# A change to a kernel

A Trainium2 kernel in raw Bass. Each change is traced through the code before it is run; then its result is given, and at the end why.

## The inputs

From the reference program:

~~~python
D_MODEL = 1024
BATCH = 1
SEQ = 1024
DEPTH = 1
CHUNK = 64
Q_BLOCK = 128
CONV_WIDTH = 512
CONV_GROUPS = 8
CONV_K = 3
MLA_HEADS = 4
QK_NOPE = 128
QK_ROPE = 64
QK_HEAD = QK_NOPE + QK_ROPE
V_HEAD = 128
Q_LORA = 384
KV_LORA = 256
MLA_WIDTH = MLA_HEADS * V_HEAD
ROPE_THETA = 10000.0
MIX_WIDTH = CONV_WIDTH + MLA_WIDTH
IN_PROJ = 3 * CONV_WIDTH + Q_LORA + KV_LORA + QK_ROPE
N_EXPERTS = 32
TOP_K = 4
D_FF = 1024
SWIGLU_LIMIT = 7.0
SWIGLU_ALPHA = 1.702
EPS = 1e-6
kernel_name = "hymba_conv_mla_moe_streaming_block"
_drawn_inputs = setup_inputs
def setup_inputs(seed: int = 0) -> dict:
    key = jax.random.key(seed)
    ks = jax.random.split(key, 18)
    def nrm(k, shape, scale):
        return jax.random.normal(k, shape, jnp.float32) * scale
    def gain(k, shape):
        return 1.0 + 0.02 * jax.random.normal(k, shape, jnp.float32)
    L = DEPTH
    return {
        "x": nrm(ks[0], (BATCH, SEQ, D_MODEL), 1.0),
        "norm_mix": gain(ks[1], (L, D_MODEL)),
        "w_in": nrm(ks[2], (L, D_MODEL, IN_PROJ), D_MODEL ** -0.5),
        "conv_w": nrm(ks[3], (L, CONV_K, CONV_WIDTH), CONV_K ** -0.5),
        "q_norm": gain(ks[4], (L, Q_LORA)),
        "w_uq": nrm(ks[5], (L, Q_LORA, MLA_HEADS * QK_HEAD), Q_LORA ** -0.5),
        "kv_norm": gain(ks[6], (L, KV_LORA)),
        "w_ukv": nrm(ks[7], (L, KV_LORA, MLA_HEADS * (QK_NOPE + V_HEAD)), KV_LORA ** -0.5),
        "q_head_norm": gain(ks[8], (L, QK_HEAD)),
        "k_head_norm": gain(ks[9], (L, QK_HEAD)),
        "w_o": nrm(ks[10], (L, MIX_WIDTH, D_MODEL), MIX_WIDTH ** -0.5),
        "norm_ffn": gain(ks[11], (L, D_MODEL)),
        "w_router": nrm(ks[12], (L, D_MODEL, N_EXPERTS), D_MODEL ** -0.5),
        "b_router": nrm(ks[13], (L, N_EXPERTS), 0.01),
        "w_gate_up": nrm(ks[14], (L, N_EXPERTS, D_MODEL, 2 * D_FF), D_MODEL ** -0.5),
        "b_gate_up": nrm(ks[15], (L, N_EXPERTS, 2 * D_FF), 0.02),
        "w_down": nrm(ks[16], (L, N_EXPERTS, D_FF, D_MODEL), D_FF ** -0.5),
        "b_down": nrm(ks[17], (L, N_EXPERTS, D_MODEL), 0.02),
    }
def setup_inputs(seed=0):
    import zlib
    import numpy as np
    out = dict(_drawn_inputs(seed))
    spreads = {}
    factors = {'q_norm': 5.887,
     'kv_norm': 4.949,
     'q_head_norm': 7.746,
     'k_head_norm': 8.0,
     'b_gate_up': 16.595,
     'b_down': 19.199,
     'norm_ffn': 4.252,
     'b_router': 5.422}
    for name, (base, spread) in spreads.items():
        noise = np.random.default_rng([zlib.crc32(name.encode()), seed]).standard_normal(out[name].shape)
        drawn = base * np.exp(spread * noise) if base else spread * noise
        out[name] = __import__('jax').numpy.asarray(drawn.astype(out[name].dtype))
    for name, factor in factors.items():
        out[name] = (out[name] * factor).astype(out[name].dtype)
    return out
~~~

## The kernel

This version passes the check below. Parts that the changes do not touch are left out, as marked.

~~~python
from contextlib import ExitStack
import numpy as np
import concourse.bass as bass
from concourse import mybir
ALU = mybir.AluOpType
ACT = mybir.ActivationFunctionType
AX_X = mybir.AxisListType.X
F32 = mybir.dt.float32
BF16 = mybir.dt.bfloat16
I32 = mybir.dt.int32
U32 = mybir.dt.uint32
P = 128
SEQ, D = 1024, 1024
NT = SEQ // P
KD = D // P
CONV, TAPS = 512, 3
NF = CONV // P
HEADS, NOPE, ROPE, VH = 4, 128, 64, 128
# ... lines 19 to 25 left out
E, TOPK, FF = 32, 4, 1024
# ... lines 27 to 32 left out
SLOTS = 160
SLOTS_B = SLOTS - P
MAX_TILES = E + (SEQ * TOPK - E) // SLOTS
LEVELS = -(-SEQ // SLOTS)
TABLE = 64
WIDTHS = [P, (P + SLOTS) // 2, SLOTS]
PIECES = 12
PIECE = 2048
NC = FF // P
ROUTE = 6
def constants():
    tok = np.arange(SEQ, dtype=np.float32).reshape(NT, P)
    inv = (np.float32(THETA) ** (-np.arange(HALF, dtype=np.float32) / np.float32(HALF))).astype(np.float32)
    ang = (tok[:, :, None] * inv[None, None, :]).astype(np.float32)
    cos = np.cos(ang).astype(np.float32).transpose(1, 0, 2).reshape(P, NT * HALF)
    sin = np.sin(ang).astype(np.float32).transpose(1, 0, 2).reshape(P, NT * HALF)
    p = np.arange(P, dtype=np.float32)[:, None]
    parts = {
        "ident": np.eye(P, dtype=np.float32),
        "before": (p < np.arange(P, dtype=np.float32)[None, :]).astype(np.float32),
        "ones": np.ones((P, P), np.float32),
# ... lines 54 to 60 stand in the diff
        "tilebase": np.tile(np.arange(NT, dtype=np.float32) * P, (P, 1)),
        "eps": np.full((P, 1), EPS, np.float32),
    }
    at, where = 0, {}
    for name, a in parts.items():
        where[name] = (at, a.shape[1])
        at += a.shape[1]
# ... lines 68 to 94 stand in the diff
        body(i, False, False)
    body(NT - 1, False, True)
class Chain:
    def __init__(self, eng, sem, wait=None):
        self.wait, self.sem, self.base, self.n = wait or eng.wait_ge, sem, 0, 0
    def at(self, base):
        self.base, self.n = base, 0
    def link(self, ins):
        self.n += 1
        ins.then_inc(self.sem, 1)
        self.wait(self.sem, self.base + self.n)
def mid(ap, n):
    return ap.rearrange("p (o n) -> p o n", o=1).to_broadcast([ap.shape[0], n, ap.shape[1]])
def last(ap, n):
    return ap.rearrange("p (n o) -> p n o", o=1).to_broadcast([ap.shape[0], ap.shape[1], n])
def build(nc, I, out):
# ... lines 111 to 114 left out
    with ctx:
        def sb(name, shape, dt=F32):
            return ctx.enter_context(nc.sbuf_tensor(name, shape, dt))
        def sem(name):
            return ctx.enter_context(nc.semaphore(name))
        consts = sb("consts", [P, NCONST])
        K = {n: consts[:, a:a + w] for n, (a, w) in where.items()}
        ident, ones = K["ident"], K["ones"]
        cosT = K["cos"].rearrange("p (t n) -> p t n", t=NT)
        sinT = K["sin"].rearrange("p (t n) -> p t n", t=NT)
        nsinT = K["nsin"].rearrange("p (t n) -> p t n", t=NT)
        g_mix = sb("g_mix", [P, KD])
# ... lines 127 to 133 left out
        psum = ctx.enter_context(nc.psum_tensor("psum", [P, 8 * 512], F32))
        bank = [psum[:, b * 512:(b + 1) * 512] for b in range(8)]
# ... lines 136 to 147 left out
        def take(*dims):
            nonlocal o
            v = view(o, *dims)
            o += int(np.prod(dims))
            return v
# ... lines 153 to 155 left out
        xt, hn, hnT = take(D), take(D), take(KD, P)
        WIDE_END = o
# ... lines 158 to 184 left out
        RING_LOW = o
        LOW_SLOTS = (WIDE_END - RING_LOW) // PIECE
        slot_at = [RING_LOW + s * PIECE for s in range(LOW_SLOTS)]
        slot_at += [SMALL_END + s * PIECE for s in range(PIECES - LOW_SLOTS)]
# ... lines 189 to 200 left out
        xT, actT, outT = take(KD, SLOTS), take(NC, SLOTS), take(KD, SLOTS)
        rows_a, rows_b = take(D), take(D)
        g_c, u_c, sg, gs_t = take(2, SLOTS), take(2, SLOTS), take(2, SLOTS), take(SLOTS)
        u2_t = take(SLOTS)
        sel = take(NT, SLOTS // 2).rearrange("p t n -> p (t n)").bitcast(BF16).rearrange("p (t n) -> p t n", t=NT)
        route = take(NT * E * ROUTE // 2).bitcast(BF16).rearrange("p (t e c) -> p t e c", t=NT, e=E)
        rank = take(NT, E)
        off = take(NT + 1, E)
# ... lines 209 to 220 stand in the diff
        pick_a, pick_b, put_a, put_b = (take(1).bitcast(U32) for _ in range(4))
        ix_a, ix_b = take(ROUTE + 2), take(ROUTE + 2)
        res_t, part = take(NT, E), take(NT, E)
        assert o <= RING_LOW - 2 * NT * E, o
        hf_dram = nc.dram_tensor("normed_rows", (SEQ + SLOTS, D), F32, kind="Internal").ap()
        acc_dram = nc.dram_tensor("sum_rows", (SEQ + SLOTS, D), F32, kind="Internal").ap()
        x_rows = I["x"][0].rearrange("(t p) n -> t p n", p=P)
# ... lines 228 to 234 stand in the diff
        low_done, c_sq, c_std, c_rstd, c_ready = sem("low_done"), sem("c_sq"), sem("c_std"), sem("c_rstd"), sem("c_ready")
        c_turned, cT_ready = sem("c_turned"), sem("cT_ready")
        cx_done, u_ready, y_ready, b_done, conv_done = sem("cx_done"), sem("u_ready"), sem("y_ready"), sem("b_done"), sem("conv_done")
        q_proj, kv_proj, head_sq, v_ready = sem("q_proj"), sem("kv_proj"), sem("head_sq"), sem("v_ready")
        head_sum, head_std, head_rstd = sem("head_sum"), sem("head_std"), sem("head_rstd")
        q_normed, k_normed, k_rot_ready, q_rot_ready, kp_ready = (sem(n) for n in ("q_normed", "k_normed", "k_rot_ready", "q_rot_ready", "kp_ready"))
        qk_turned, qT_ready, kT_ready = sem("qk_turned"), sem("qT_ready"), sem("kT_ready")
        pool_chain, dve_chain = sem("pool_chain"), sem("dve_chain")
        w_o_in, w_r_in, row_in, bias_in = sem("w_o_in"), sem("w_r_in"), sem("row_in"), sem("bias_in")
        bias_turned, bias_ready = sem("bias_turned"), sem("bias_ready")
        s_done, s_max, exp_done = sem("s_done"), sem("s_max"), sem("exp_done")
        turn_a, turn_a_read, turn_b, turn_b_read = sem("turn_a"), sem("turn_a_read"), sem("turn_b"), sem("turn_b_read")
        pv_done, o_ready, wo_done, h_ready = sem("pv_done"), sem("o_ready"), sem("wo_done"), sem("h_ready")
        hx_in = [sem(f"hx_in{b}") for b in range(2)]
        h_sq, h_std, h_rstd, hf_ready = sem("h_sq"), sem("h_std"), sem("h_rstd"), sem("hf_ready")
        h_out, hf_out = sem("h_out"), sem("hf_out")
        rt_done, lg_read, top_ready, e_ready, gate_ready = (sem(n) for n in ("rt_done", "lg_read", "top_ready", "e_ready", "gate_ready"))
        zero_ready, zero_out = sem("zero_ready"), sem("zero_out")
# ... lines 253 to 260 stand in the diff
        down_done, outT_ready = sem("down_done"), sem("outT_ready")
        rows_turned, rows_ready, rows_free, scattered, final_out = (sem(n) for n in ("rows_turned", "rows_ready", "rows_free", "scattered", "final_out"))
        block = ctx.enter_context(nc.Block())
        steps = attention_steps()
        use_a, use_b = {}, {}
        for st in steps:
            kind, n = st
            if kind in ("TP", "OT", "HT"):
                use_a[st] = len(use_a) + 1
            if kind == "HT" or (kind == "TP" and n // HEADS >= 4):
                use_b[st] = len(use_b) + 1
        RT_H, halves = {}, 0
        for kind, n in steps:
            halves += kind == "WO"
            if kind == "RT":
# ... lines 276 to 284 stand in the diff
            sp.dma_start(gq_row[:], I["q_head_norm"].to_broadcast([P, QKH])).then_inc(small_in, 16)
            sp.dma_start(gk_row[:], I["k_head_norm"].to_broadcast([P, QKH])).then_inc(small_in, 16)
            for j in range(TAPS):
                sp.dma_start(taps[:, j, :], I["conv_w"][0, j].rearrange("(k p) -> p k", p=P), allow_slow_non_contiguous=True).then_inc(small_in, 16)
            sp.dma_start(w_in[:, :, CONV:3 * CONV], w_in_v[:, :, CONV:3 * CONV]).then_inc(w_cx_in, 16)
            sp.dma_start(w_in[:, :, 0:CONV], w_in_v[:, :, 0:CONV]).then_inc(w_b_in, 16)
            sp.dma_start(w_uq, I["w_uq"][0].rearrange("(k p) n -> p k n", p=P)).then_inc(w_uq_in, 16)
            sp.dma_start(w_ukv, I["w_ukv"][0].rearrange("(k p) n -> p k n", p=P)).then_inc(w_ukv_in, 16)
            def load_x(i, first, last_tile):
# ... lines 294 to 296 left out
                sp.dma_start(xt, x_rows[bass.ds(i + 1, 1)].rearrange("a p n -> (a p) n")).then_inc(x_in, 16)
# ... lines 298 to 304 left out
            sp.dma_start(bias_rows[0:E, 0:2 * FF], I["b_gate_up"][0]).then_inc(bias_in, 16)
            sp.dma_start(bias_rows[0:E, 2 * FF:], I["b_down"][0]).then_inc(bias_in, 16)
            sp.dma_start(br_row[0:1, :], I["b_router"]).then_inc(bias_in, 16)
            sp.dma_start(w_o, I["w_o"][0].rearrange("(k p) n -> p k n", p=P)).then_inc(w_o_in, 16)
            sp.dma_start(w_r, I["w_router"][0].rearrange("(k p) n -> p k n", p=P)).then_inc(w_r_in, 16)
# ... lines 310 to 316 stand in the diff
                    src = w_gu_v[bass.ds(e, 1), :, :, col:col + 256]
                    dst = w_gu[piece]
                else:
# ... lines 320 to 326 stand in the diff
                sp.dma_start(acc_dram[i * P:(i + 1) * P, :], h_sb[b]).then_inc(h_out, 16)
                sp.wait_ge(hf_ready, i + 1)
                sp.dma_start(hf_dram[i * P:(i + 1) * P, :], hf).then_inc(hf_out, 16)
                if i + 2 < NT:
                    sp.wait_ge(h_out, 16 * (i + 1))
                    sp.dma_start(h_sb[b], x_rows[i + 2]).then_inc(hx_in[b], 16)
# ... lines 333 to 340 stand in the diff
                    for piece in range(PIECES):
                        if piece < 8 and piece % 2 == 0:
# ... lines 343 to 349 stand in the diff
        @block.gpsimd
        def _(pool):
            g = nc.gpsimd
            def wait(sem, value):
                pool.wait_ge(sem, value)
                pool.sem_inc(pool_passed, 1)
            POOL_LINKS = 7
            ch = Chain(pool, pool_chain, wait)
            g.memset(u[:, :, 0:TAPS - 1], 0.0).then_inc(zero_ready, 1)
            def rotate(x, heads, i, dst, tmp):
# ... lines 360 to 362 left out
                d4 = dst.rearrange("p (h s n) -> p h s n", h=heads, s=2)
                g.tensor_tensor(t4[:, 0, :, 0, :], x4[:, :, 0, :], cs, ALU.mult)
                g.tensor_tensor(t4[:, 0, :, 1, :], x4[:, :, 1, :], cs, ALU.mult)
                g.tensor_tensor(t4[:, 1, :, 0, :], x4[:, :, 1, :], ns, ALU.mult)
# ... lines 367 to 373 stand in the diff
                if not first:
                    wait(k_rot_ready, i)
                    wait(q_rot_ready, i)
                kp3 = cn[:, QL + KVL:LOW].rearrange("p (h n) -> p h n", h=1)
                rotate(kp3, 1, i, kp_rot, kp_t).then_inc(kp_ready, 1)
                wait(u_ready, i + 1)
                if not first:
                    wait(conv_done, i)
                ch.link(g.tensor_tensor(conv_y, u[:, :, 0:P], last(taps[:, 0, :], P), ALU.mult))
                ch.link(g.tensor_tensor(conv_t, u[:, :, 1:P + 1], last(taps[:, 1, :], P), ALU.mult))
                ch.link(g.tensor_tensor(conv_y, conv_y, conv_t, ALU.add))
                ch.link(g.tensor_tensor(conv_t, u[:, :, 2:P + 2], last(taps[:, 2, :], P), ALU.mult))
                ch.link(g.tensor_copy(u[:, :, 0:TAPS - 1], u[:, :, P:P + TAPS - 1]))
                g.tensor_tensor(conv_y, conv_y, conv_t, ALU.add).then_inc(y_ready, 1)
                wait(q_normed, i * HEADS + HEADS)
                if not first:
                    wait(qk_turned, i)
                rotate(q_raw[:, :, NOPE:], HEADS, i, q_rot, rope_t).then_inc(q_rot_ready, 1)
            tiles(pool, body)
            wait(tables_ready, 1)
# ... lines 394 to 396 left out
            wait(zero_ready, 4)
# ... lines 398 to 400 left out
            wait(zero_out, 16 * 4)
            pool.sem_inc(rows_free, 1)
            def gather(col):
                g.tensor_copy(pick_a, row_a[:, bass.ds(col, 1)]).then_inc(pick_ready, 1)
                g.tensor_copy(pick_b[0:SLOTS_B, :], row_b[0:SLOTS_B, bass.ds(col, 1)]).then_inc(pick_ready, 1)
                wait(pick_ready, col * 2)
                g.indirect_dma_start(xg_a, None, hf_dram, bass.IndirectOffsetOnAxis(
                    ap=pick_a, axis=0)).then_inc(gathered, 16)
                g.indirect_dma_start(xg_b[0:SLOTS_B, :], None, hf_dram, bass.IndirectOffsetOnAxis(
                    ap=pick_b[0:SLOTS_B, :], axis=0)).then_inc(gathered, 16)
            def scatter(col):
                wait(rows_ready, col * 4 + 4)
                g.tensor_copy(put_a, row_a[:, bass.ds(col, 1)]).then_inc(put_ready, 1)
                g.tensor_copy(put_b[0:SLOTS_B, :], row_b[0:SLOTS_B, bass.ds(col, 1)]).then_inc(put_ready, 1)
                wait(put_ready, col * 2 + 2)
                g.indirect_dma_start(acc_dram, bass.IndirectOffsetOnAxis(ap=put_a, axis=0),
                                     rows_a, None, compute_op=ALU.add).then_inc(scattered, 16)
                g.indirect_dma_start(acc_dram, bass.IndirectOffsetOnAxis(ap=put_b[0:SLOTS_B, :], axis=0),
                                     rows_b[0:SLOTS_B, :], None, compute_op=ALU.add).then_inc(scattered, 16)
                wait(scattered, col * 32 + 32)
                pool.sem_inc(rows_free, 1)
            n_tiles = pool.value_load(n_i[0:1, 0:1], min_val=1, max_val=MAX_TILES)
            wait(h_out, 16 * NT)
            wait(hf_out, 16 * NT)
            wait(idx_ready, 4)
            gather(1)
            with pool.Fori(0, MAX_TILES) as t:
                with pool.If(t < n_tiles):
                    wait(idx_ready, t * 4 + 8)
                    wait(x_turned, t * 3 + 3)
                    wait(gathered, t * 32 + 32)
# ... lines 432 to 435 left out
        def _(act):
            A = nc.scalar.activation
            act.wait_ge(consts_in, 16)
# ... lines 439 to 443 left out
            def norm_x(j, first):
                act.wait_ge(x_in, j * 16 + 16)
                if not first:
                    act.wait_ge(hn_turned, j)
                A(hn, xt, ACT.Square, scale=1.0 / D ** 0.5, accum_out=ms_x).then_inc(x_sq, 1)
# ... lines 449 to 451 left out
                A(hn, xt, ACT.Copy, scale=rstd_x).then_inc(hn_ready, 1)
# ... lines 453 to 460 left out
            def body(i, first, last_tile):
# ... lines 462 to 490 left out
                for c in range(2):
                    src = kv[c].rearrange("p (h s n) -> p h s n", h=2, s=2)[:, :, 1, :]
                    dst = v_sb[:, bass.ds(i, 1), c * 256:(c + 1) * 256].rearrange("p a (h n) -> p (a h) n", h=2)
                    A(dst, src, ACT.Copy).then_inc(v_ready, 1)
# ... lines 495 to 503 left out
            for kind, n in steps:
                if kind == "S":
# ... lines 506 to 508 left out
                    if n >= 2:
                        act.wait_ge(turn_a, use_a[("TP", n - 2)])
                        if ("TP", n - 2) in use_b:
                            act.wait_ge(turn_b, use_b[("TP", n - 2)])
# ... lines 513 to 533 left out
                if kind == "WO" and n % 2:
                    i = n // 2
                    act.wait_ge(h_ready, n + 1)
                    if i:
                        act.wait_ge(turn_a, use_a[("HT", i - 1)])
                        act.wait_ge(turn_b, use_b[("HT", i - 1)])
# ... lines 540 to 546 left out
            act.wait_ge(tables_ready, 1)
            act.wait_ge(zero_ready, 4)
            act.sem_inc(outT_ready, 8)
# ... lines 550 to 578 left out
        def _(pe):
            mm, tr = nc.tensor.matmul, nc.tensor.transpose
            pe.wait_ge(consts_in, 16)
# ... lines 582 to 671 left out
            for kind, n in steps:
                if kind == "S":
# ... lines 674 to 677 left out
                    for c in range(0, (i + 1) * P, 512):
                        w = min(512, (i + 1) * P - c)
                        dst = bank[(n % 2) * 2 + c // 512][:, 0:w]
# ... lines 681 to 684 left out
                if kind in ("TP", "OT", "HT"):
# ... lines 686 to 688 left out
                    if kind == "TP":
                        pe.wait_ge(exp_done, n + 1)
                        src = [prob[n % 2][:, k * P:(k + 1) * P] for k in range(n // HEADS + 1)]
                    if kind == "OT":
                        pe.wait_ge(o_ready, HEADS * (n + 1))
                        src = [o_sb[:, k * P:(k + 1) * P] for k in range(HEADS)]
                    if kind == "HT":
                        pe.wait_ge(hf_ready, n + 1)
                        src = [hf[:, k * P:(k + 1) * P] for k in range(KD)]
                    for k, s in enumerate(src[0:4]):
                        ins = tr(bank[4][:, k * P:(k + 1) * P], s, ident)
                    ins.then_inc(turn_a, 1)
                    if len(src) > 4:
# ... lines 702 to 704 left out
                        for k, s in enumerate(src[4:]):
                            ins = tr(bank[5][:, k * P:(k + 1) * P], s, ident)
                        ins.then_inc(turn_b, 1)
                if kind == "PV":
                    i, h = n // HEADS, n % HEADS
                    pe.wait_ge(turn_a_read, use_a[("TP", n)])
                    if n:
                        pe.wait_ge(o_ready, n)
                    for k in range(i + 1):
                        if k == 4:
                            pe.wait_ge(turn_b_read, use_b[("TP", n)])
                        ins = mm(bank[6][:, h * VH:(h + 1) * VH], probT[n % 2][:, k, :],
                                 v_sb[:, k, h * VH:(h + 1) * VH], start=(k == 0), stop=(k == i))
                    ins.then_inc(pv_done, 1)
                if kind == "WO":
                    i, c = n // 2, n % 2
                    if n == 0:
                        pe.wait_ge(w_o_in, 16)
                    if c == 0:
                        pe.wait_ge(turn_a_read, use_a[("OT", i)])
                        if i > 1:
                            pe.wait_ge(lg_read, i - 1)
                    if n:
                        pe.wait_ge(h_ready, n)
                    for k in range(2 * NF):
                        lhs = convT[:, k, i * P:(i + 1) * P] if k < NF else attnT[:, k - NF, :]
                        ins = mm(bank[7], lhs, w_o[:, k, c * 512:(c + 1) * 512], start=(k == 0), stop=(k == 2 * NF - 1))
                    ins.then_inc(wo_done, 1)
                if kind == "RT":
                    pe.wait_ge(turn_a_read, use_a[("HT", n)])
                    pe.wait_ge(turn_b_read, use_b[("HT", n)])
                    pe.wait_ge(w_r_in, 16)
                    pe.wait_ge(h_ready, RT_H[n])
                    if n:
                        pe.wait_ge(lg_read, n)
                    for k in range(KD):
                        mm(bank[7][:, 0:E], hfT[:, k, :], w_r[:, k, :], start=(k == 0), stop=False)
                    mm(bank[7][:, 0:E], ones[0:1, :], br_row[0:1, :], start=False, stop=True).then_inc(rt_done, 1)
            pe.wait_ge(gate_ready, NT)
# ... lines 744 to 749 stand in the diff
                for c0, cn_, dst in ((0, P, bank[7][:, 496:496 + ROUTE]),
                                     (P, SLOTS_B, bank[7][0:SLOTS_B, 504:504 + ROUTE])):
                    for k in range(NT):
                        rhs = route[:, k, bass.ds(e, 1), :].rearrange("p a c -> p (a c)")
                        ins = mm(dst, sel[:, k, c0:c0 + cn_], rhs, start=(k == 0), stop=(k == NT - 1))
                ins.then_inc(idx_done, 1)
            def turn_x(t):
                pe.wait_ge(gathered, t * 32 + 32)
                for k in range(KD):
                    bk, col = bank[5 + k // 3], (k % 3) * SLOTS
                    tr(bk[:, col:col + P], xg_a[:, k * P:(k + 1) * P], ident)
                    ins = tr(bk[:, col + P:col + SLOTS], xg_b[0:SLOTS_B, k * P:(k + 1) * P],
                             ident[0:SLOTS_B, 0:SLOTS_B])
                    if k % 3 == 2 or k == KD - 1:
                        ins.then_inc(x_turned, 1)
            def turn_rows(col, part_b):
# ... lines 766 to 770 left out
                for d in range(KD):
                    ins = tr(bank[5 + d // 4][0:pn, (d % 4) * P:(d % 4 + 1) * P], outT[:, d, c0:c0 + pn], ident)
                ins.then_inc(rows_turned, 1)
            def gate_up(t, c, width):
# ... lines 775 to 777 left out
                if c % 2 == 0:
                    pe.wait_ge(w_exp_in[2 * q], t * 16 + 16)
                for k in range(KD):
                    mm(bk[:, 0:width], w_gu[2 * q][:, k, cc:cc + P], xT[:, k, 0:width], start=(k == 0), stop=(k == KD - 1))
                if c % 2 == 0:
                    pe.wait_ge(w_exp_in[2 * q + 1], t * 16 + 16)
                for k in range(KD):
                    ins = mm(bk[:, SLOTS:SLOTS + width], w_gu[2 * q + 1][:, k, cc:cc + P], xT[:, k, 0:width],
                             start=(k == 0), stop=(k == KD - 1))
                ins.then_inc(gu_done, 1)
            def down(t, q, width):
                pe.wait_ge(w_exp_in[8 + q], t * 16 + 16)
# ... lines 790 to 792 left out
                for kk in range(2):
                    for d in range(KD):
                        ins = mm(bank[2 + d // 3][:, (d % 3) * SLOTS:(d % 3) * SLOTS + width],
                                 w_dn[q][:, kk, d * P:(d + 1) * P], actT[:, 2 * q + kk, 0:width],
                                 start=(q == 0 and kk == 0 and d % 3 == 0), stop=(q == 3 and kk == 1),
                                 skip_group_check=True)
                ins.then_inc(down_done, 1)
            pe.wait_ge(route_ready, 1)
# ... lines 801 to 807 stand in the diff
                gate_up(t, 1, width)
                turn_rows(t, False)
                index(t + 1)
                gate_up(t, 2, width)
# ... lines 812 to 819 left out
            with pe.Fori(0, MAX_TILES) as t:
                with pe.If(t < n_tiles):
                    tokens = pe.value_load(held_i[0:1, bass.ds(t, 1)], min_val=0, max_val=SEQ)
                    with pe.If(tokens < WIDTHS[0] + 1):
                        expert_tile(t, WIDTHS[0])
                    with pe.Else():
                        with pe.If(tokens < WIDTHS[1] + 1):
                            expert_tile(t, WIDTHS[1])
                        with pe.Else():
                            expert_tile(t, WIDTHS[2])
            pe.wait_ge(xT_ready, n_tiles * 3 + 3)
            turn_rows(n_tiles, False)
            turn_rows(n_tiles, True)
        @block.vector
        def _(dve):
# ... lines 835 to 841 stand in the diff
            def rstd(j):
                dve.wait_ge(x_std, j + 1)
                V.reciprocal(rstd_x, std_x).then_inc(x_rstd, 1)
            def hnT_out(j, first):
                dve.wait_ge(hn_turned, j + 1)
                if not first:
                    dve.wait_ge(b_done, j)
                for c in range(2):
                    V.tensor_tensor(hnT[:, 4 * c:4 * c + 4, :], bank[c].rearrange("p (k n) -> p k n", k=4),
                                    last(g_mix[:, 4 * c:4 * c + 4], P), ALU.mult).then_inc(hnT_ready, 1)
            def kT_out(j):
                dve.wait_ge(qk_turned, j + 1)
                V.tensor_copy(kT_n[:, :, bass.ds(j * P, P)],
                              bank[1].rearrange("p (h n) -> p h n", h=HEADS)).then_inc(kT_ready, 1)
# ... lines 856 to 861 stand in the diff
                V.tensor_scalar(cn[:, 0:QL], bank[5][:, 0:QL], c_rs[:, 0:1], None, ALU.mult).then_inc(c_ready, 1)
                V.tensor_scalar(cn[:, QL:QL + KVL], bank[6][:, 0:KVL], c_rs[:, 1:2], None, ALU.mult).then_inc(c_ready, 1)
                V.tensor_tensor(cn[:, QL + KVL:], bank[6][:, KVL:KVL + ROPE], gk_row[:, NOPE:], ALU.mult).then_inc(c_ready, 1)
                if not first:
                    kT_out(i - 1)
                dve.wait_ge(cx_done, i + 1)
                if not first:
# ... lines 869 to 871 left out
                V.tensor_tensor(u[:, :, TAPS - 1:], c_gate, bank[3].rearrange("p (f n) -> p f n", f=NF),
                                ALU.mult).then_inc(u_ready, 1)
                dve.wait_ge(c_turned, i + 1)
                if not first:
                    dve.wait_ge(kv_proj, i)
                V.tensor_tensor(cT[:, 0:NCQ, :], bank[0][:, 0:QL].rearrange("p (k n) -> p k n", k=NCQ),
                                last(g_q[:, 0:NCQ], P), ALU.mult).then_inc(cT_ready, 1)
                V.tensor_tensor(cT[:, NCQ:, :], bank[1][:, 0:KVL].rearrange("p (k n) -> p k n", k=NCKV),
                                last(g_q[:, NCQ:], P), ALU.mult).then_inc(cT_ready, 1)
                dve.wait_ge(b_done, i + 1)
                dve.wait_ge(y_ready, i + 1)
                V.tensor_tensor(convT[:, :, bass.ds(i * P, P)], bank[4].rearrange("p (f n) -> p f n", f=NF),
                                conv_y, ALU.mult).then_inc(conv_done, 1)
# ... lines 885 to 887 left out
                V.tensor_scalar(hs[:, HEADS:], hs[:, HEADS:], kp_ss, None, ALU.add).then_inc(head_sum, 1)
# ... lines 889 to 891 left out
                for h in range(HEADS):
                    V.scalar_tensor_tensor(q_raw[:, h, :], bank[5 + h // 2][:, (h % 2) * QKH:(h % 2) * QKH + QKH],
                                           hrs[:, h:h + 1], gq_row[:], ALU.mult, ALU.mult).then_inc(q_normed, 1)
                kv = [bank[7], bank[3]]
                dve.wait_ge(v_ready, i * 2 + 2)
                for h in range(HEADS):
                    V.scalar_tensor_tensor(k_nope[:, h, :], kv[h // 2][:, (h % 2) * 256:(h % 2) * 256 + NOPE],
                                           hrs[:, HEADS + h:HEADS + h + 1], gk_row[:, 0:NOPE],
                                           ALU.mult, ALU.mult).then_inc(k_normed, 1)
                dve.wait_ge(kp_ready, i + 1)
                V.tensor_tensor(k_rot.rearrange("p (h n) -> p h n", h=HEADS), mid(kp_rot, HEADS),
                                last(hrs[:, HEADS:], ROPE), ALU.mult).then_inc(k_rot_ready, 1)
# ... lines 904 to 914 left out
            for kind, n in steps:
                if kind == "S":
# ... lines 917 to 922 left out
                    V.tensor_scalar(mx[:, n:n + 1], mx[:, n:n + 1], -SCALE, None, ALU.mult).then_inc(s_max, 1)
                if (kind, n) in use_b:
                    dve.wait_ge(turn_b, use_b[(kind, n)])
                    src = bank[5]
                    if kind == "TP":
# ... lines 928 to 930 left out
                        V.tensor_copy(probT[n % 2][:, 4:4 + m, :],
                                      src[:, 0:m * P].rearrange("p (k n) -> p k n", k=m)).then_inc(turn_b_read, 1)
                    else:
                        if n:
                            dve.wait_ge(rt_done, n)
                        V.tensor_copy(hfT[:, 4:8, :], src.rearrange("p (k n) -> p k n", k=4)).then_inc(turn_b_read, 1)
                if kind == "PV":
# ... lines 938 to 940 left out
                    if h == 0 and i:
                        dve.wait_ge(turn_a, use_a[("OT", i - 1)])
                    V.tensor_scalar(o_sb[:, h * VH:(h + 1) * VH], bank[6][:, h * VH:(h + 1) * VH],
                                    rs[:, n:n + 1], None, ALU.mult).then_inc(o_ready, 1)
                if kind == "WO":
# ... lines 946 to 948 left out
                    V.tensor_tensor(h_sb[i % 2][:, c * 512:(c + 1) * 512], h_sb[i % 2][:, c * 512:(c + 1) * 512],
                                    bank[7], ALU.add).then_inc(h_ready, 1)
                    if c:
# ... lines 952 to 955 left out
                        V.scalar_tensor_tensor(hf, h_sb[i % 2], rs_h[:, i:i + 1], gf_row,
                                               ALU.mult, ALU.mult).then_inc(hf_ready, 1)
                if kind == "RT":
                    dve.wait_ge(rt_done, n + 1)
                    V.tensor_copy(lg, bank[7][:, 0:E]).then_inc(lg_read, 1)
                    dve.wait_ge(lg_read, n + 1)
                    ch.link(V.max(top8, lg))
                    V.tensor_scalar(nm[:, n:n + 1], top8[:, 0:1], -1.0, None, ALU.mult).then_inc(top_ready, 1)
                    ch.link(V.max_index(idx8, top8, lg))
                    ch.link(V.tensor_copy(idxf, idx8))
                    ch.link(V.tensor_scalar(mask[:, n, :], K["expert"], idxf[:, 0:1], None, ALU.is_equal))
                    for k in range(1, TOPK):
                        ch.link(V.scalar_tensor_tensor(mask[:, n, :], K["expert"], idxf[:, k:k + 1], mask[:, n, :],
                                                       ALU.is_equal, ALU.add))
                    dve.wait_ge(e_ready, n + 1)
                    ch.link(V.tensor_tensor(em, em, mask[:, n, :], ALU.mult))
                    ch.link(V.reduce_sum(gsum[:, 0:1], em, AX_X))
                    ch.link(V.reciprocal(gsum[:, 1:2], gsum[:, 0:1]))
                    V.tensor_scalar(gate[:, n, :], em, gsum[:, 1:2], None, ALU.mult).then_inc(gate_ready, 1)
# ... lines 975 to 979 left out
            for t in range(NT):
                ch.link(V.tensor_tensor(off[:, t + 1, :], off[:, t, :], bank[1][:, t * E:(t + 1) * E], ALU.add))
            ch.link(V.tensor_tensor(rank, off[:, 0:NT, :], bank[0][:, 0:NT * E].rearrange("p (t e) -> p t e", t=NT), ALU.add))
            ch.link(V.scalar_tensor_tensor(rank, rank, 1.0, mask, ALU.add, ALU.mult))
            ch.link(V.tensor_scalar(rank, rank, -1.0, None, ALU.add))
            count = off[:, NT, :]
            ch.link(V.tensor_scalar(used, count, 0.0, None, ALU.is_gt))
            for j in range(1, LEVELS):
                ch.link(V.scalar_tensor_tensor(used, count, float(j * SLOTS), used, ALU.is_gt, ALU.add))
            ch.link(V.tensor_copy(cum[:, 0, :], used))
            src, s = 0, 1
            while s < E:
                V.tensor_copy(cum[:, 1 - src, 0:s], cum[:, src, 0:s])
# ... lines 993 to 1007 stand in the diff
            V.memset(route[:, :, :, 2], 1.0)
            ch.link(V.tensor_copy(route[:, :, :, 3], gate))
            ch.link(V.tensor_tensor(res_t, gate, route[:, :, :, 3], ALU.subtract))
            ch.link(V.tensor_copy(route[:, :, :, 4], res_t))
            ch.link(V.tensor_tensor(res_t, res_t, route[:, :, :, 4], ALU.subtract))
            ch.link(V.tensor_copy(route[:, :, :, 5], res_t))
            V.tensor_copy(row_a[:, 0:1], K["pad"][:, 0:1])
            V.tensor_copy(row_b[:, 0:1], K["pad"][:, 1:2])
            V.memset(gate_a[:, 0:1], 0.0)
            V.memset(gate_b[:, 0:1], 0.0).then_inc(route_ready, 1)
            dve.wait_ge(tables_ready, 1)
            dve.wait_ge(route_ready, 1)
            n_tiles = dve.value_load(n_i[0:1, 0:1], min_val=1, max_val=MAX_TILES)
            D_LINKS = 1 + 2 * 2 + NC
            start = ch.base + ch.n
            dve.sem_inc(gu_read, 4)
            def select(t):
                e = dve.value_load(te_i[0:1, bass.ds(t, 1)], min_val=0, max_val=E - 1)
                r = rank[:, :, bass.ds(e, 1)].rearrange("p t a -> p (t a)")
                ch.link(V.tensor_scalar(rl, r, jt_f[:, bass.ds(t, 1)], None, ALU.subtract))
                V.tensor_tensor(sel, mid(K["slot"], NT), last(rl, SLOTS), ALU.is_equal).then_inc(sel_ready, 1)
            def index_out(t):
                dve.wait_ge(idx_done, t + 1)
                for pn, col, ix, rows, gates, c in ((P, 496, ix_a, row_a, gate_a, 0),
                                                    (SLOTS_B, 504, ix_b, row_b, gate_b, 1)):
                    ch.link(V.tensor_copy(ix[0:pn, 0:ROUTE], bank[7][0:pn, col:col + ROUTE]))
                    ch.link(V.tensor_scalar(ix[0:pn, ROUTE:ROUTE + 1], ix[0:pn, 2:3], K["npad"][0:pn, c:c + 1],
                                            K["pad"][0:pn, c:c + 1], ALU.mult, ALU.add))
                    V.tensor_scalar(rows[0:pn, bass.ds(t + 1, 1)], ix[0:pn, 0:1], ix[0:pn, 1:2],
                                    ix[0:pn, ROUTE:ROUTE + 1], ALU.add, ALU.add).then_inc(idx_ready, 1)
                    V.tensor_reduce(gates[0:pn, bass.ds(t + 1, 1)], ix[0:pn, 3:6], AX_X, ALU.add).then_inc(idx_ready, 1)
            def xT_out(t):
                for r in range(3):
                    m = 3 if r < 2 else KD - 6
                    dve.wait_ge(x_turned, t * 3 + r + 1)
                    V.tensor_copy(xT[:, 3 * r:3 * r + m, :],
                                  bank[5 + r][:, 0:m * SLOTS].rearrange("p (k n) -> p k n", k=m)).then_inc(xT_ready, 1)
            def clamp(t, e, c):
                bk, b = bank[c % 2], c % 2
                dve.wait_ge(gu_done, t * NC + c + 1)
                V.tensor_scalar(g_c[:, b, :], bk[:, 0:SLOTS], bguT[:, c, bass.ds(e, 1)], LIMIT,
                                ALU.add, ALU.min).then_inc(gu_read, 1)
                V.tensor_scalar(u_c[:, b, :], bk[:, SLOTS:2 * SLOTS], bguT[:, NC + c, bass.ds(e, 1)], -LIMIT,
                                ALU.add, ALU.max).then_inc(gu_read, 1)
            def product(t, c):
                b = c % 2
                dve.wait_ge(gu_read, t * 16 + 2 * c + 6)
                V.tensor_scalar(u2_t, u_c[:, b, :], LIMIT, 1.0, ALU.min, ALU.add)
                dve.wait_ge(sig_ready, t * NC + c + 1)
                ch.link(V.tensor_tensor(gs_t, g_c[:, b, :], sg[:, b, :], ALU.mult))
                ins = V.tensor_tensor(actT[:, c, :], u2_t, gs_t, ALU.mult)
                ins.then_inc(act_ready, 1)
# ... lines 1060 to 1072 stand in the diff
            with dve.Fori(0, MAX_TILES) as t:
                with dve.If(t < n_tiles):
                    ch.at(t * D_LINKS + start)
                    e = dve.value_load(te_i[0:1, bass.ds(t, 1)], min_val=0, max_val=E - 1)
                    select(t + 1)
# ... lines 1078 to 1087 left out
_INS = ["x", "norm_mix", "w_in", "conv_w", "q_norm", "w_uq", "kv_norm", "w_ukv", "q_head_norm", "k_head_norm",
        "w_o", "norm_ffn", "w_router", "b_router", "w_gate_up", "b_gate_up", "w_down", "b_down"]
def kernel(**inputs):
# ... lines 1091 to 1095 left out
    for name in _INS:
        a = _np.ascontiguousarray(inputs[name])
        arrays[f"in_{name}"] = a
        args[name] = nc.dram_tensor(f"in_{name}", a.shape, mybir.dt.from_np(a.dtype), kind="ExternalInput").ap()
# ... lines 1100 to 1103 left out
~~~

## The check

Each version is built for the chip and then run in the instruction-level simulator with its race detector on. The run must end, and the outputs must be finite and agree with the reference within bounds. A version can fail by a data race, a semaphore race, a deadlock, NaN or inf, wrong values, a read of memory that it has not written, or a refusal by the build. The simulator fills memory that was never written with NaN and refuses most reads of bytes that still belong to an earlier tile.

## Change 1, to the kernel above

~~~diff
--- before.py
+++ after.py
@@ -54,7 +54,6 @@
         "slot": np.tile(np.arange(SLOTS, dtype=np.float32), (P, 1)),
         "cos": cos, "sin": sin, "nsin": -sin,
         "expert": np.tile(np.arange(E, dtype=np.float32), (P, 1)),
-        "tile": np.tile(np.arange(TABLE, dtype=np.float32), (P, 1)),
         "pad": np.concatenate([SEQ + p, SEQ + P + p], 1),
         "npad": np.concatenate([-(SEQ + p), -(SEQ + P + p)], 1),
         "tokp": p,
@@ -68,27 +67,27 @@
     return np.ascontiguousarray(np.concatenate(list(parts.values()), 1).astype(np.float32)), where
 def attention_steps():
     steps = []
-    for i in range(NT):
-        for h in range(HEADS):
-            n = i * HEADS + h
+    units = NT * HEADS
+    for n in range(units + 2):
+        i, h = n // HEADS, n % HEADS
+        if n < units:
             steps.append(("S", n))
-            if h == 1 and i > 1:
-                steps.append(("RT", i - 2))
-            if n:
-                steps += [("TP", n - 1), ("PV", n - 1)]
-            if i:
-                if h == 1:
-                    steps.append(("OT", i - 1))
-                if h == 2:
-                    steps.append(("WO", 2 * (i - 1)))
-                if h == 3:
-                    steps.append(("WO", 2 * (i - 1) + 1))
-            if h == 0 and i > 1:
-                steps.append(("HT", i - 2))
-    last = NT * HEADS - 1
-    steps += [("TP", last), ("PV", last), ("HT", NT - 2), ("RT", NT - 2), ("OT", NT - 1), ("WO", 2 * NT - 2),
-              ("WO", 2 * NT - 1), ("HT", NT - 1), ("RT", NT - 1)]
-    return steps
+        if n >= 2:
+            steps.append(("PV", n - 2))
+        if h == 0 and i > 1:
+            steps.append(("WO", 2 * (i - 2) + 1))
+        if h == 2 and i > 1:
+            steps.append(("HT", i - 2))
+        if h == 2 and i:
+            steps.append(("OT", i - 1))
+        if h == 3 and i > 1:
+            steps.append(("RT", i - 2))
+        if h == 3 and i:
+            steps.append(("WO", 2 * (i - 1)))
+        if 0 < n <= units:
+            steps.append(("TP", n - 1))
+    e = NT - 1
+    return steps + [("OT", e), ("HT", e - 1), ("RT", e - 1), ("WO", 2 * e), ("WO", 2 * e + 1), ("HT", e), ("RT", e)]
 def tiles(eng, body):
     body(0, True, False)
     with eng.Fori(1, NT - 1) as i:
@@ -209,12 +208,10 @@
         rl = take(NT)
         cum = take(2, E)
         used = take(E)
-        cmp_t = take(TABLE, E)
-        held_t = take(TABLE, E)
-        te_f, jt_f = take(TABLE), take(TABLE)
-        held = take(TABLE)
+        first_t, past_e, at_e, prod = take(E), take(E), take(E), take(2, E)
+        tab, spread = take(3), take(P)
+        jt_f = take(TABLE)
         held_i = take(TABLE).bitcast(I32)
-        taken = take(E)
         te_i, n_i = take(TABLE).bitcast(I32), take(1).bitcast(I32)
         row_a, row_b = take(TABLE).bitcast(U32), take(TABLE).bitcast(U32)
         gate_a, gate_b = take(TABLE), take(TABLE)
@@ -228,7 +225,7 @@
         w_in_v = I["w_in"][0].rearrange("(k p) n -> p k n", p=P)
         w_gu_v = I["w_gate_up"][0].rearrange("e (k p) n -> e p k n", p=P)
         w_dn_v = I["w_down"][0].rearrange("e (k p) n -> e p k n", p=P)
-        consts_in, small_in, x_in = sem("consts_in"), sem("small_in"), sem("x_in")
+        consts_in, g_mix_in, small_in, x_in = sem("consts_in"), sem("g_mix_in"), sem("small_in"), sem("x_in")
         w_low_in, w_cx_in, w_b_in, w_uq_in, w_ukv_in = (sem(n) for n in ("w_low_in", "w_cx_in", "w_b_in", "w_uq_in", "w_ukv_in"))
         x_sq, x_std, x_rstd, hn_ready = sem("x_sq"), sem("x_std"), sem("x_rstd"), sem("hn_ready")
         hn_turned, hnT_ready = sem("hn_turned"), sem("hnT_ready")
@@ -253,8 +250,9 @@
         pool_passed = sem("pool_passed")
         pick_ready, put_ready = sem("pick_ready"), sem("put_ready")
         rank_mm, tables_ready, route_ready = sem("rank_mm"), sem("tables_ready"), sem("route_ready")
-        held_ready = sem("held_ready")
+        tab_ready, tab_turned = sem("tab_ready"), sem("tab_turned")
         w_exp_in = [sem(f"w_exp_in{s}") for s in range(PIECES)]
+        early_in = sem("early_in")
         sel_ready, idx_done, idx_ready, gathered = sem("sel_ready"), sem("idx_done"), sem("idx_ready"), sem("gathered")
         x_turned, xT_ready = sem("x_turned"), sem("xT_ready")
         gu_done, gu_read, sig_ready, act_ready = sem("gu_done"), sem("gu_read"), sem("sig_ready"), sem("act_ready")
@@ -276,9 +274,9 @@
                 RT_H[n] = halves
         @block.sync
         def _(sp):
+            sp.dma_start(xt, x_rows[0]).then_inc(x_in, 16)
             sp.dma_start(consts[:], consts_dram).then_inc(consts_in, 16)
-            sp.dma_start(xt, x_rows[0]).then_inc(x_in, 16)
-            sp.dma_start(g_mix[:], I["norm_mix"][0].rearrange("(k p) -> p k", p=P), allow_slow_non_contiguous=True).then_inc(small_in, 16)
+            sp.dma_start(g_mix[:], I["norm_mix"][0].rearrange("(k p) -> p k", p=P), allow_slow_non_contiguous=True).then_inc(g_mix_in, 16)
             sp.dma_start(w_in[:, :, 3 * CONV:], w_in_v[:, :, 3 * CONV:]).then_inc(w_low_in, 16)
             sp.dma_start(g_q[:, 0:NCQ], I["q_norm"][0].rearrange("(k p) -> p k", p=P), allow_slow_non_contiguous=True).then_inc(small_in, 16)
             sp.dma_start(g_q[:, NCQ:], I["kv_norm"][0].rearrange("(k p) -> p k", p=P), allow_slow_non_contiguous=True).then_inc(small_in, 16)
@@ -310,7 +308,7 @@
             sp.dma_start(gf_row, I["norm_ffn"].to_broadcast([P, D])).then_inc(row_in, 16)
             for i in range(2):
                 sp.dma_start(h_sb[i], x_rows[i]).then_inc(hx_in[i], 16)
-            def weights(t, e, piece):
+            def weights(e, piece, signal):
                 q = piece // 2
                 if piece < 8:
                     col = q * 256 + (piece % 2) * FF
@@ -320,7 +318,9 @@
                     k = 2 * (piece - 8)
                     src = w_dn_v[bass.ds(e, 1), :, k:k + 2, :]
                     dst = w_dn[piece - 8]
-                sp.dma_start(dst, src.rearrange("a p k n -> (a p) k n")).then_inc(w_exp_in[piece], 16)
+                sp.dma_start(dst, src.rearrange("a p k n -> (a p) k n")).then_inc(signal, 16)
+            for piece in range(LOW_SLOTS):
+                weights(0, piece, early_in)
             for i in range(NT):
                 b = i % 2
                 sp.wait_ge(h_ready, 2 * (i + 1))
@@ -333,8 +333,16 @@
             sp.wait_ge(tables_ready, 1)
             n_tiles = sp.value_load(n_i[0:1, 0:1], min_val=1, max_val=MAX_TILES)
             e0 = sp.value_load(te_i[0:1, 0:1], min_val=0, max_val=E - 1)
-            for piece in range(PIECES):
-                weights(0, e0, piece)
+            sp.wait_ge(early_in, 16 * LOW_SLOTS)
+            with sp.If(e0 < 1):
+                for piece in range(LOW_SLOTS):
+                    sp.sem_inc(w_exp_in[piece], 16)
+            with sp.Else():
+                for piece in range(LOW_SLOTS):
+                    weights(e0, piece, w_exp_in[piece])
+            sp.wait_ge(gathered, 32)
+            for piece in range(LOW_SLOTS, PIECES):
+                weights(e0, piece, w_exp_in[piece])
             with sp.Fori(1, MAX_TILES) as t:
                 with sp.If(t < n_tiles):
                     e = sp.value_load(te_i[0:1, bass.ds(t, 1)], min_val=0, max_val=E - 1)
@@ -343,7 +351,7 @@
                             sp.wait_ge(gu_done, t * NC - NC + piece + 2)
                         if piece >= 8:
                             sp.wait_ge(down_done, t * 4 - 4 + piece - 7)
-                        weights(t, e, piece)
+                        weights(e, piece, w_exp_in[piece])
             sp.wait_ge(rows_free, n_tiles + 2)
             sp.dma_start(out[0], acc_dram[0:SEQ, :]).then_inc(final_out, 16)
             sp.wait_ge(final_out, 16)
@@ -367,7 +375,7 @@
                 ch.link(g.tensor_tensor(t4[:, 1, :, 1, :], x4[:, :, 0, :], sn, ALU.mult))
                 return g.tensor_tensor(dst, tmp[:, 0:heads * ROPE], tmp[:, heads * ROPE:2 * heads * ROPE], ALU.add)
             wait(consts_in, 16)
-            wait(small_in, 16 * 8)
+            wait(small_in, 16 * 7)
             def body(i, first, last_tile):
                 ch.at(i * POOL_LINKS)
                 wait(c_ready, i * 3 + 3)
@@ -744,6 +752,10 @@
             masks = mask.rearrange("p t e -> p (t e)")
             mm(bank[0][:, 0:NT * E], K["before"], masks, start=True, stop=True)
             mm(bank[1][:, 0:NT * E], ones, masks, start=True, stop=True).then_inc(rank_mm, 1)
+            pe.wait_ge(tab_ready, 1)
+            mm(bank[2][:, 0:P], spread, ident, start=True, stop=True)
+            mm(bank[2][0:1, 128:128 + P], tab[:, 0:1], ident, start=True, stop=True)
+            mm(bank[2][0:1, 256:256 + P], tab[:, 2:3], ident, start=True, stop=True).then_inc(tab_turned, 1)
             def index(t):
                 pe.wait_ge(sel_ready, t + 1)
                 e = pe.value_load(te_i[0:1, bass.ds(t, 1)], min_val=0, max_val=E - 1)
@@ -801,7 +813,6 @@
             n_tiles = pe.value_load(n_i[0:1, 0:1], min_val=1, max_val=MAX_TILES)
             index(0)
             turn_x(0)
-            pe.wait_ge(held_ready, 1)
             def expert_tile(t, width):
                 pe.wait_ge(xT_ready, t * 3 + 3)
                 gate_up(t, 0, width)
@@ -835,7 +846,7 @@
             V = nc.vector
             ch = Chain(dve, dve_chain)
             dve.wait_ge(consts_in, 16)
-            dve.wait_ge(small_in, 16 * 8)
+            dve.wait_ge(g_mix_in, 16)
             ms_x, std_x, rstd_x = stat[:, 0:1], stat[:, 1:2], stat[:, 2:3]
             c_sd, c_rs, kp_ss = stat[:, 5:7], stat[:, 7:9], stat[:, 9:10]
             hs, hsd, hrs = stat[:, 10:18], stat[:, 18:26], stat[:, 26:34]
@@ -856,6 +867,8 @@
             def body(i, first, last_tile):
                 if not last_tile:
                     rstd(i + 1)
+                if first:
+                    dve.wait_ge(small_in, 16 * 7)
                 dve.wait_ge(c_std, i + 1)
                 V.reciprocal(c_rs, c_sd).then_inc(c_rstd, 1)
                 dve.wait_ge(c_rstd, i + 1)
@@ -993,15 +1006,26 @@
                 ch.link(V.tensor_tensor(cum[:, 1 - src, s:], cum[:, src, s:], cum[:, src, 0:E - s], ALU.add))
                 src, s = 1 - src, 2 * s
             total = cum[:, src, :]
-            done = last(K["tile"], E)
-            ch.link(V.tensor_tensor(cmp_t, done, mid(total, TABLE), ALU.is_ge))
-            ch.link(V.tensor_reduce(te_f, cmp_t, AX_X, ALU.add))
-            ch.link(V.tensor_tensor(cmp_t, cmp_t, mid(used, TABLE), ALU.mult))
-            ch.link(V.tensor_reduce(jt_f, cmp_t, AX_X, ALU.add))
-            ch.link(V.tensor_tensor(jt_f, K["tile"], jt_f, ALU.subtract))
-            ch.link(V.tensor_scalar(jt_f, jt_f, float(SLOTS), None, ALU.mult))
-            ch.link(V.tensor_scalar(te_i, te_f, float(E - 1), None, ALU.min))
-            V.tensor_copy(n_i, total[:, E - 1:E]).then_inc(tables_ready, 1)
+            tile_no = K["tokp"]
+            ch.link(V.tensor_tensor(first_t, total, used, ALU.subtract))
+            V.tensor_scalar(past_e, total, tile_no, None, ALU.is_le)
+            ch.link(V.tensor_scalar(at_e, first_t, tile_no, None, ALU.is_le))
+            V.tensor_reduce(tab[:, 0:1], past_e, AX_X, ALU.add)
+            V.tensor_tensor(prod[:, 0, :], past_e, used, ALU.mult)
+            ch.link(V.tensor_tensor(at_e, at_e, past_e, ALU.subtract))
+            V.tensor_reduce(tab[:, 1:2], prod[:, 0, :], AX_X, ALU.add)
+            ch.link(V.tensor_tensor(prod[:, 1, :], at_e, count, ALU.mult))
+            ch.link(V.tensor_reduce(tab[:, 2:3], prod[:, 1, :], AX_X, ALU.add))
+            V.tensor_scalar(tab[:, 0:1], tab[:, 0:1], float(E - 1), None, ALU.min)
+            ch.link(V.tensor_scalar(tab[:, 1:2], tab[:, 1:2], tile_no, -float(SLOTS), ALU.subtract, ALU.mult))
+            V.tensor_tensor(tab[:, 2:3], tab[:, 2:3], tab[:, 1:2], ALU.subtract)
+            V.tensor_scalar(spread, ones, tab[:, 1:2], None, ALU.mult).then_inc(tab_ready, 1)
+            dve.wait_ge(tab_turned, 1)
+            V.tensor_copy(n_i, total[:, E - 1:E])
+            V.tensor_copy(jt_f, bank[2][:, 0:TABLE])
+            V.tensor_copy(held_i[0:1, :], bank[2][0:1, 256:256 + TABLE])
+            ch.link(V.tensor_copy(te_i[0:1, :], bank[2][0:1, 128:128 + TABLE]))
+            V.engine_nop().then_inc(tables_ready, 1)
             flat = "p t e -> p (t e)"
             V.tensor_copy(route[:, :, :, 0].rearrange(flat), K["tokp"].to_broadcast([P, NT * E]))
             V.tensor_copy(route[:, :, :, 1], last(K["tilebase"], E))
@@ -1060,13 +1084,6 @@
                 dve.wait_ge(act_ready, t * NC + c + 1)
             ch.at(start)
             select(0)
-            ch.link(V.tensor_tensor(taken, total, used, ALU.subtract))
-            ch.link(V.tensor_tensor(held_t, done, mid(taken, TABLE), ALU.is_ge))
-            ch.link(V.tensor_tensor(cmp_t, done, mid(total, TABLE), ALU.is_ge))
-            ch.link(V.tensor_tensor(cmp_t, held_t, cmp_t, ALU.subtract))
-            ch.link(V.tensor_tensor(cmp_t, cmp_t, mid(count, TABLE), ALU.mult))
-            ch.link(V.tensor_reduce(held, cmp_t, AX_X, ALU.add))
-            V.tensor_tensor(held_i, held, jt_f, ALU.subtract).then_inc(held_ready, 1)
             index_out(0)
             xT_out(0)
             start = ch.base + ch.n
~~~

### Trace

1. Hunks in order.
 - `constants()` drops "tile".
 - `attention_steps()` is rewritten: PV lags S by two, and OT, WO, HT and RT move. It touches banks 0-7, `prob`, `probT`, `hfT`, `o_sb`, `use_a`, `use_b`, `RT_H`.
 - Table buffers: `cmp_t`, `held_t`, `te_f`, `held`, `taken` go; `first_t`, `past_e`, `at_e`, `prod`, `tab`, `spread` come.
 - Semaphores: `g_mix_in`, `tab_ready`, `tab_turned`, `early_in` are added; `held_ready` goes.
 - Sync: `xt` loads before `consts`; `g_mix` has its own semaphore; early expert 0 weights go to the low ring slots; an If on `e0`; a wait on `gathered`.
 - Pool: the `small_in` count becomes 7.
 - PE: three matmuls into bank 2; the wait on `held_ready` goes.
 - DVE: `g_mix_in` wait, later `small_in` wait, a new table computation, and removal of the old held block.

2. Step coverage. The loop runs n = 0..33.
 - WO: even ones at h == 3 for i = 1..7 give 0, 2, ..., 12; odd ones at h == 0 for i = 2..8 give 1, 3, ..., 13; the tail adds 14 and 15.
 - HT and RT: 0..5 in the loop, 6 and 7 in the tail. OT: 0..6, then 7.
 - PV runs 0..31 and TP 0..31.
 Every step occurs once.

3. Does PV 4i before OT i-1 deadlock? At n = 10, PE runs S 10, PV 8, HT 0, OT 1, TP 9. PV 8 waits `o_ready` 8, supplied by PV 0..7. DVE at PV 8 waits `turn_a` for OT 1. OT 1 on PE needs `o_ready` 8, which is already there, and the bank 4 read of HT 0, which is not a DVE bank 5 copy. DVE reads bank 5 for HT 0 after its PV 8, and PE does not need that read before OT 1. No cycle appears in the printed lines.

4. Is `probT` reused too early? TP n-1 fills slot (n-1)%2, last used by PV n-3, which PE issued one step before. The waits on the copying side lie in left-out lines. No reordering of PV n-3 against TP n-1 occurs, so the order those lines need is still available.

5. Bank 7: WO and RT share it. RT n writes `bank[7][:, 0:E]`; DVE reads it with `V.tensor_copy(lg, bank[7][:, 0:E]).then_inc(lg_read, 1)`. WO writes all of bank 7. What holds WO back until the `lg` copy is done?
 PE's WO branch is printed whole. For c == 0 it has `turn_a_read` of ("OT", i), then `if i > 1: pe.wait_ge(lg_read, i - 1)`, then `pe.wait_ge(h_ready, n)`.
 At n = 11 the new list gives S 11, PV 9, RT 0, WO 2, TP 10. For WO 2, i = 1, so no `lg_read` wait is issued at all. `h_ready` 2 is met by WO 0 and WO 1, and WO 1 was at n = 8. OT 1 was at n = 10, before RT 0.
 So PE goes from the last RT 0 matmul straight to the first WO 2 matmul, with no wait that follows the `lg` copy.

6. Was the same count safe before? In the old list RT i-2 stood at h == 1, ahead of OT i-1 and of the PVs that follow. PE's PV 9 at the old n = 10 waited `o_ready` 9, which DVE raised at PV 8, after RT 0 in its own in-order stream. That closed the gap indirectly for WO 2. The new list puts PV 9 before RT 0, and PV 9 now waits on PV 8, which DVE handles a step before RT 0. The indirect ordering is gone.

7. Middle trip, n = 19 (i = 4): RT 2, then WO 6. WO 6 has i = 3 and waits `lg_read` 2, met by RT 0 and RT 1. RT 2's copy would make it 3. The wait is one short. Tail: RT 6, then WO 14 with i = 7, waiting `lg_read` 6, while RT 6's copy raises 7. OT 7 now comes before RT 6, so its read adds nothing either.

8. Could DVE finish the copy by chance? DVE starts it only after `rt_done`, which the last RT matmul raises on completion. PE's next instruction is a WO matmul into the same bank, with its waits already satisfiable. The DVE read of columns 0-31 and the PE write of columns 0-511 are unordered. The Trainium skill's PSUM page says that a TensorE write and a VectorE read on the same bank and quadrant at once are a collision, which hardware neither arbitrates nor stalls. The bytes overlap too, so `lg` may hold partial WO sums. The race is there on every schedule, for i = 2..7 and the tail.

9. Early weights. `weights(0, piece, early_in)` runs before attention ends and writes slots from `RING_LOW` up, in part formerly `xt`, `hn`, `hnT` space. The waits before it (lines 298 to 304) are left out, so the retirement of the projection's readers cannot be judged. All `LOW_SLOTS` transfers are waited for by full count before the If. In the Else branch the second load follows that wait, so there is no write-after-write overlap.

10. `sp.sem_inc(w_exp_in[piece], 16)` in the If branch gives PE its 16, after `early_in`; later loads add 16 each. The DMA page says a DMA semaphore should be zero at first DMA use, and here it can be 16. That is a minor doubt, met far later than bank 7.

11. `sp.wait_ge(gathered, 32)`: `gather(1)` needs `idx_ready` 4, from DVE's `index_out(0)`, from PE's `index(0)`, none of which need expert weights. No cycle.

12. Small inputs: two `g_q`, `gq_row`, `gk_row` and three taps are seven, matching `16 * 7`. `hnT_out` uses only `g_mix`, waited for by `g_mix_in`. Any ACT or PE wait on `small_in` would be in left-out lines.

13. Tables: column 1 becomes (sum of used - t) * -160, the slot offset; column 2 becomes count minus that. PE waits `tab_ready`, and the DVE copies wait `tab_turned`. The bank 2 ranges 0-127, 128-255 and 256-383 are disjoint, and none of the three matmuls accumulates. `held_i` is written before `tables_ready`, so removing the `held_ready` wait is covered for PE by `route_ready`, raised later on DVE. Operands are legal: one PSUM input at most, 4-byte outputs.

14. Weighing. The table work and the small semaphores look sound, and the early loads rest partly on unseen lines. The bank 7 fault is first met at n = 11, in attention, before any of those, and is independent of timing. The race detector should report PE's WO 2 against DVE's `lg` copy in bank 7. Forecast: a data race.

Verdict before the run: it fails with a data race (chance of passing: 4 in 100).

### Result

The version failed with a data race.

~~~text
PsumBankConflict: PSUM bank conflict (core 0): DVE READ(psum) and the earlier PE WRITE(psum) both use PSUM bank 7, partitions 0-31, and nothing orders them: the earlier instruction is PE instruction #1309 and engine DVE is only synchronized with PE instructions through #1301.
Prior Instruction I-2075 :  PE Matmult out=[dt.float32@psum_set+3584:[[4096, 128], [1, 512]]] in=[dt.float32@area_set+7168:[[51190, 128], [1, 512]], dt.float32@area_set+13184:[[51190, 128], [1, 128]]] start_tensor_calc=False stop_tensor_calc=True tile_size=(128, 128) tile_position=(0, 0)  update:S[wo_done]++1
Current Instruction I-4506 : DVE TensorCopy wait:S[rt_done]>=1 out=[dt.float32@area_set+29184:[[51190, 128], [1, 32]]] in=[dt.float32@psum_set+3584:[[4096, 128], [1, 32]]]  update:S[lg_read]++1
~~~

## Why change 1 failed

Another version passed the same check. Against the failing version:

~~~diff
--- before.py
+++ after.py
@@ -730,8 +730,8 @@
                         pe.wait_ge(w_o_in, 16)
                     if c == 0:
                         pe.wait_ge(turn_a_read, use_a[("OT", i)])
-                        if i > 1:
-                            pe.wait_ge(lg_read, i - 1)
+                        if i:
+                            pe.wait_ge(lg_read, i)
                     if n:
                         pe.wait_ge(h_ready, n)
                     for k in range(2 * NF):
~~~

The new `attention_steps()` puts RT i-2 directly before WO 2(i-1). Within WO's own numbering, RT i-1 comes just before WO 2i, yet PE still waits only `if i > 1: pe.wait_ge(lg_read, i - 1)`.

At n = 11 the order is S 11, PV 9, RT 0, WO 2, TP 10. WO 2 has i = 1, so it issues no `lg_read` wait. Its `h_ready` 2 comes from WO 0 and WO 1, and OT 1 was issued at n = 10. WO's eight matmuls can thus overwrite bank 7 while DVE copies `bank[7][:, 0:E]`. The message fits: I-4506 waits `rt_done` 1 (RT 0), DVE is synchronized through #1301, and I-2075, #1309, is eight later and updates `wo_done`.

In the passing kernel RT 0 came at n = 9, before PV 8. PE's PV 9 waited `o_ready` 9, raised by DVE's PV 8 after the copy, and only then came WO 2.

The repair, `if i: pe.wait_ge(lg_read, i)`, makes WO 2 wait for RT 0's copy and WO 14 for RT 6's. This is a real cure. The deciding rule is the message's: two engines on one bank and partitions need an order. The PSUM page says the chip neither arbitrates nor stalls, so an overlap there is an error with wrong data (not run).

The trace in hindsight. The forecast was right. Steps 5 and 6 decided it: WO 2 follows RT 0 with no `lg_read` wait, and PV 9 no longer supplies the missing order. The eight matmuls after #1301, the last of them #1309, agree with that. One remark in step 14 is false: bank 7 is not met "before any of those". The waits on `g_mix_in` and `small_in` come before attention, and the sync engine issues the early loads ahead of its first `h_ready` wait; only the table work comes later. The verdict does not rest on that remark.

Step 3 rested partly on left-out lines for the bank 4 read, as did step 4 for `probT`, step 9 for the retirement of the low ring's earlier users and step 12 for other `small_in` waits.

The passing version differs only in the `lg_read` lines, so for the simulator, and on the branches that its run took, it settles the early loads, the new tables, the count of seven and the absence of a deadlock. It still has step 10's `sem_inc` before a DMA on the same semaphore; what a chip makes of that is not run.

To carry over. When a static step list is reordered, recount each wait whose constant encodes the old order, such as `lg_read, i - 1`. For each PSUM bank shared by two producers, check that the second producer waits for the read of the first one's result, since the old order may have supplied that wait indirectly.
